# A change to a kernel

A Trainium2 kernel in Tile. Each change is traced through the code before it is run; then its result is given, and at the end why.

## The inputs

From the reference program:

~~~python
D_MODEL = 1024
BATCH = 1
SEQ = 1024
DEPTH = 1
D_MIX = D_MODEL
ATTN_WIDTH = D_MIX // 2
HEAD_DIM = 64
N_HEADS = ATTN_WIDTH // HEAD_DIM
WINDOWS = (128, 512, 2048)
DILATIONS = (1, 4, 16)
BLOCK = 128
PAD_UNIT = max(DILATIONS) * BLOCK
SSM_WIDTH = D_MIX - ATTN_WIDTH
SSM_GROUP = 16
SSM_GROUPS = SSM_WIDTH // SSM_GROUP
SSM_STATE = 64
D_FF = 4 * D_MODEL
PROJ_WIDTH = 3 * ATTN_WIDTH + SSM_WIDTH
EPS = 1e-6
NEG_INF = -1e30
DT_MIN, DT_MAX = 1e-3, 1e-1
kernel_name = "hymba_longnet_s5_hybrid"
_drawn_inputs = setup_inputs
def setup_inputs(seed: int = 0) -> dict:
    key = jax.random.key(seed)
    ks = jax.random.split(key, 20)
    L, G, P, C = DEPTH, SSM_GROUPS, SSM_STATE, SSM_GROUP
    nrm = lambda k, shape, scale: jax.random.normal(k, shape, jnp.float32) * scale
    x = nrm(ks[0], (BATCH, SEQ, D_MODEL), 1.0)
    norm1_g = 1.0 + nrm(ks[1], (L, D_MODEL), 0.02)
    w_in = nrm(ks[2], (L, D_MODEL, PROJ_WIDTH), D_MODEL ** -0.5)
    q_norm_g = 1.0 + nrm(ks[3], (L, HEAD_DIM), 0.02)
    k_norm_g = 1.0 + nrm(ks[4], (L, HEAD_DIM), 0.02)
    ssm_a_re = -0.5 + nrm(ks[5], (L, G, P), 0.01)
    ssm_a_im = math.pi * jnp.arange(P, dtype=jnp.float32)[None, None, :] + nrm(ks[6], (L, G, P), 0.01)
    ssm_log_dt = jax.random.uniform(ks[7], (L, G), jnp.float32, math.log(DT_MIN), math.log(DT_MAX))
    ssm_b_re = nrm(ks[8], (L, G, P, C), (2 * C) ** -0.5)
    ssm_b_im = nrm(ks[9], (L, G, P, C), (2 * C) ** -0.5)
    ssm_c_re = nrm(ks[10], (L, G, C, P), (2 * P) ** -0.5)
    ssm_c_im = nrm(ks[11], (L, G, C, P), (2 * P) ** -0.5)
    ssm_d = nrm(ks[12], (L, G, C), 1.0)
    glu_w = nrm(ks[13], (L, SSM_WIDTH, SSM_WIDTH), SSM_WIDTH ** -0.5)
    glu_b = nrm(ks[14], (L, SSM_WIDTH), 0.01)
    attn_out_norm_g = 1.0 + nrm(ks[15], (L, ATTN_WIDTH), 0.02)
    ssm_out_norm_g = 1.0 + nrm(ks[16], (L, SSM_WIDTH), 0.02)
    w_out = nrm(ks[17], (L, D_MIX, D_MODEL), D_MIX ** -0.5)
    norm2_g = 1.0 + nrm(ks[18], (L, D_MODEL), 0.02)
    k_up, k_down = jax.random.split(ks[19])
    w_mlp_up = nrm(k_up, (L, D_MODEL, D_FF), D_MODEL ** -0.5)
    w_mlp_down = nrm(k_down, (L, D_FF, D_MODEL), D_FF ** -0.5)
    return {"x": x, "norm1_g": norm1_g, "w_in": w_in, "q_norm_g": q_norm_g, "k_norm_g": k_norm_g,
            "ssm_a_re": ssm_a_re, "ssm_a_im": ssm_a_im, "ssm_log_dt": ssm_log_dt,
            "ssm_b_re": ssm_b_re, "ssm_b_im": ssm_b_im, "ssm_c_re": ssm_c_re, "ssm_c_im": ssm_c_im,
            "ssm_d": ssm_d, "glu_w": glu_w, "glu_b": glu_b,
            "attn_out_norm_g": attn_out_norm_g, "ssm_out_norm_g": ssm_out_norm_g,
            "w_out": w_out, "norm2_g": norm2_g, "w_mlp_up": w_mlp_up, "w_mlp_down": w_mlp_down}
def setup_inputs(seed=0):
    import zlib
    import numpy as np
    out = dict(_drawn_inputs(seed))
    spreads = {}
    factors = {'q_norm_g': 4.666,
     'k_norm_g': 5.871,
     'ssm_a_re': 200.0,
     'glu_b': 8.0,
     'attn_out_norm_g': 71.065,
     'ssm_out_norm_g': 69.381,
     'norm2_g': 13.925,
     'ssm_a_im': 25.496,
     'ssm_log_dt': 27.152,
     'ssm_b_re': 35.56,
     'ssm_b_im': 35.84,
     'ssm_c_re': 36.016,
     'ssm_c_im': 35.776}
    for name, (base, spread) in spreads.items():
        noise = np.random.default_rng([zlib.crc32(name.encode()), seed]).standard_normal(out[name].shape)
        drawn = base * np.exp(spread * noise) if base else spread * noise
        out[name] = __import__('jax').numpy.asarray(drawn.astype(out[name].dtype))
    for name, factor in factors.items():
        out[name] = (out[name] * factor).astype(out[name].dtype)
    return out
~~~

## The kernel

This version passes the check below. Parts that the changes do not touch are left out, as marked.

~~~python
import math
from contextlib import ExitStack
import concourse.bass as bass
import concourse.tile as tile
from concourse import mybir
from concourse._compat import with_exitstack
F32 = mybir.dt.float32
F32R = mybir.dt.float32r
AF = mybir.ActivationFunctionType
OP = mybir.AluOpType
AX = mybir.AxisListType
EPS = 1e-6
T = 1024
E_F32 = 2.71828174591064453125
E_FIX = 1.0 - math.log(E_F32)
MAGIC = 12582912.0
TWO_PI_1 = 6.28125
TWO_PI_2 = 1.934051513671875e-03
TWO_PI_3 = 2.0 * math.pi - TWO_PI_1 - TWO_PI_2
GELU_C = 0.044715
GELU_S = math.sqrt(2.0 / math.pi)
PACK, PACK_W = {}, 0
for _n, _s in (("g1", (8,)), ("a_re", (16,)), ("a_im", (16,)), ("ldt", (16,)), ("d_col", (4,)), ("dmask", (16,)),
               ("gmix", (8,)), ("gqk", (2,)), ("glu_bc", (4,)), ("b_re", (16, 16)), ("b_im", (16, 16)),
               ("c_re", (16, 16)), ("c_im", (16, 16)), ("ident", (128,))):
# ... lines 26 to 28 left out
def hybrid_layer_kernel(ctx: ExitStack, tc: tile.TileContext, io: dict, out: bass.AP):
    nc = tc.nc
    PE, ACT, DVE, POOL = nc.tensor, nc.scalar, nc.vector, nc.gpsimd
    consts = ctx.enter_context(tc.tile_pool(name="consts", bufs=1))
    dram = ctx.enter_context(tc.tile_pool(name="dram", bufs=1, space=bass.MemoryType.DRAM))
    rawp = ctx.enter_context(tc.tile_pool(name="rawp", bufs=2))
    wp = ctx.enter_context(tc.tile_pool(name="wp", bufs=5))
    pk = consts.tile([128, PACK_W], F32, name="pack")
    nc.scalar.dma_start(out=pk[:, :8], in_=io["pack"][:, :8])
    prm = {}
    for nm, (o, shp) in PACK.items():
        n = math.prod(shp)
        v = pk[:, o:o + n]
        prm[nm] = v.rearrange("p (a b) -> p a b", b=shp[1]) if len(shp) == 2 else v
    g1, gmix, gqk, ident, glu_bc = (prm[n] for n in ("g1", "gmix", "gqk", "ident", "glu_bc"))
    ebase = consts.tile([128, 16], F32, name="ebase")
    DVE.memset(ebase, E_F32)
    mhalf = consts.tile([128, 16], F32, name="mhalf")
    DVE.memset(mhalf, -0.5)
    ones = consts.tile([128, 1], F32, name="ones")
    DVE.memset(ones, 1.0)
    rstd1 = consts.tile([128, 8], F32, name="rstd1")
    r2 = consts.tile([128, 8], F32, name="r2")
    rsm = consts.tile([128, 8, 2], F32, name="rsm")
    d_u = dram.tile([T, 512], F32, name="d_u")
    d_x = dram.tile([8, 128, 2, 8, 128], F32, name="d_x")
    d_kz = dram.tile([4, 128, 240], F32, name="d_kz")
    d_hz = dram.tile([4, 128, T], F32, name="d_hz")
    d_mix = dram.tile([8, 128, T], F32, name="d_mix")
    d_x2 = [dram.tile([128, 1024], F32, name=f"d_x2{t}") for t in range(8)]
    d_h = [dram.tile([4, 4, 128, 512], F32, name=f"d_h{c}") for c in range(4)]
    def rsqrt(out_, in_, mul, n):
        v = consts.tile([128, 8], F32, tag="rsq", name="rsq", bufs=4)
        POOL.tensor_scalar(v[:, :n], in_, mul, EPS, op0=OP.mult, op1=OP.add)
        POOL.tensor_tensor(out_, v[:, :n], mhalf[:, :n], op=OP.pow)
    def split(h, l, src, eng=DVE):
        ACT.activation(h, src, AF.Copy)
        eng.tensor_tensor(l, src, h.bitcast(F32), op=OP.subtract)
    def split_scaled(h, l, src, scale):
        ACT.activation(h, src, AF.Copy, scale=scale)
        DVE.scalar_tensor_tensor(l, src, scale, h.bitcast(F32), op0=OP.mult, op1=OP.subtract)
    def load_w(name, src, n, c, gains=None, g0=0, raw=None, w=None):
        if w is None:
            w = wp.tile([128, 2, n, c], F32R, tag="w", name=name)
        if raw is None:
            raw = rawp.tile([128, 1024], F32, tag="raw", name=name + "_r")
        rv = raw[:, :n * c].rearrange("p (k c) -> p k c", c=c)
        nc.sync.dma_start(out=rv, in_=src)
        if gains is None:
            split(w[:, 0], w[:, 1], rv)
        else:
            for k in range(n):
                split_scaled(w[:, 0, k], w[:, 1, k], rv[:, k], gains[:, g0 + k:g0 + k + 1])
        return w
    def load_rows(name, src, c, gains):
        return [load_w(f"{name}{i}", src[:, 2 * i:2 * i + 2, :], 2, c, gains, 2 * i) for i in range(4)]
    def mm3(ps, ah, al, bh, bl, start, stop, more=False):
        PE.matmul(ps, lhsT=ah, rhs=bh, start=start, stop=False, skip_group_check=more)
        PE.matmul(ps, lhsT=ah, rhs=bl, start=False, stop=False, skip_group_check=more)
        PE.matmul(ps, lhsT=al, rhs=bh, start=False, stop=stop, skip_group_check=more)
    def cmul(eng, o_r, o_i, a_r, a_i, b_r, b_i, t1, t2, conj=False, eng2=None):
        e2 = eng2 or eng
        eng.tensor_tensor(t1, a_r, b_r, op=OP.mult)
        eng.tensor_tensor(t2, a_i, b_i, op=OP.mult)
        e2.tensor_tensor(o_r, t1, t2, op=OP.add if conj else OP.subtract)
        eng.tensor_tensor(t1, a_r, b_i, op=OP.mult)
        eng.tensor_tensor(t2, a_i, b_r, op=OP.mult)
        e2.tensor_tensor(o_i, t1, t2, op=OP.subtract if conj else OP.add)
    psum = ctx.enter_context(tc.tile_pool(name="psum", bufs=2, space=bass.MemoryType.PSUM))
    big_a = ctx.enter_context(tc.tile_pool(name="big_a", bufs=1, reuse_waits="tile"))
    big_b = []
    def place(n, shape, dtype, name):
        return (big_a if n < 6 else big_b[0]).tile(shape, dtype, tag=f"g{n}", name=name)
    turns = {}
    def place_turn(ns, shape, dtype, name):
        k = turns[ns] = turns.get(ns, -1) + 1
        return place(ns[k % len(ns)], shape, dtype, name)
    def bank(tag, name, bufs=None):
        return psum.tile([128, 512], F32, tag=tag, name=name, bufs=bufs)
    def s_bank(name):
        return bank("s", name, 3)
    def tr_bank(name):
        return bank("tr", name, 2)
    def mm_bank(name):
        return bank("mm", name, 2)
    def po_bank(name):
        return bank("po", name, 1)
    ssm = ExitStack()
    sp = ssm.enter_context(tc.tile_pool(name="sp", bufs=1))
    sp2 = ssm.enter_context(tc.tile_pool(name="sp2", bufs=2))
    def q_tile(shape, name):
        return sp.tile(shape, F32, tag="q", name=name, bufs=4)
    def kv_tiles(p):
        k, v, q0, q1 = (6, 7, 8, 9) if p % 2 else (2, 3, 4, 5)
        return (place(k, [128, 2, T], F32R, "K2"), [place(q, [128, 2, T], F32R, "Qd") for q in (q0, q1)],
                place(v, [128, 8, 2, 128], F32R, "V2"))
    wu = []
    def first_x(t):
        raw = rawp.tile([128, 1024], F32, tag="raw", name="xr")
        nc.sync.dma_start(out=raw, in_=io["x_t"][t])
        xt = place_turn((0, 1), [128, 2, 1024], F32R, "xt")
        split(xt[:, 0], xt[:, 1], raw, POOL if t % 2 else DVE)
        if not wu:
            for i in range(4):
                r = q_tile([128, 1024], f"wu{i}_r")
                w = sp.tile([128, 2, 2, 512], F32R, tag="ec", name="wu", bufs=3) if i == 3 else \
                    sp.tile([128, 2, 2, 512], F32R, tag="U", name="wu", bufs=2) if i else None
                wu.append(load_w(f"wu{i}", io["w_u"][:, 2 * i:2 * i + 2, :], 2, 512, g1, 2 * i, r, w))
        if t == 1:
            nc.scalar.dma_start(out=pk[:, 8:], in_=io["pack"][:, 8:])
        nc.sync.dma_start(out=d_x[t].rearrange("p a k m -> p a (k m)"), in_=xt.bitcast(F32))
        xn = sp2.tile([128, 1024], F32, tag="D", name="xn")
        nc.sync.dma_start(out=xn, in_=io["x"][t * 128:(t + 1) * 128, :])
        ms = sp2.tile([128, 1], F32, tag="ms", name="ms")
        ACT.activation(xn, xn, AF.Square, accum_out=ms)
        r = rstd1[:, t:t + 1]
        rsqrt(r, ms, 1.0 / 1024, 1)
        POOL.tensor_scalar(r2[:, t:t + 1], r, r, 1.0 / 64, op0=OP.mult, op1=OP.mult)
        ps = s_bank("psu")
        xv = xt.rearrange("p a (k m) -> p a k m", k=8)
        for k in range(8):
            mm3(ps, xv[:, 0, k], xv[:, 1, k], wu[k // 2][:, 0, k % 2], wu[k // 2][:, 1, k % 2], k == 0, k == 7)
        us = sp.tile([128, 512], F32, tag="t", name="us", bufs=5)
        ACT.activation(us, ps, AF.Copy, scale=r)
        nc.sync.dma_start(out=d_u[t * 128:(t + 1) * 128, :], in_=us)
        return xt
    def u_turn(q):
        u2 = sp.tile([128, 2, 1024], F32, tag="U", name=f"U{q}", bufs=2)
        ur = u2[:, 0].rearrange("p (t c) -> p t c", t=8)
        nc.sync.dma_start(out=ur, in_=d_u.rearrange("(m t) c -> m t c", t=8)[:, :, 128 * q:128 * q + 128])
        ug = u2[:, 1].rearrange("p (g t c) -> p g t c", g=8, t=8)
        POOL.tensor_scalar(ug, ur.rearrange("p t (g c) -> p g t c", g=8), 1.0, 1.0, op0=OP.mult, op1=OP.mult)
        u = u2[:, 0].rearrange("p (g m) -> p g m", g=8)
        for hb in range(2):
            ps = tr_bank("psut")
            for j in range(4):
                g = 4 * hb + j
                PE.transpose(ps[:, j * 128:(j + 1) * 128], ug[:, g].rearrange("p t c -> p (t c)"), ident)
            dst = u[:, 4 * hb:4 * hb + 4].rearrange("p g m -> p (g m)")
            if hb:
                ACT.activation(dst, ps, AF.Copy)
            else:
                DVE.tensor_copy(dst, ps)
        return u
    S = {}
    def ssm_params():
        def tiny(name):
            return sp.tile([128, 16], F32, name=name)
        def precise_exp(o, x):
            POOL.tensor_tensor(o, ebase, x, op=OP.pow)
            fx = sp2.tile([128, 16], F32, tag="fx", name="fx")
            DVE.scalar_tensor_tensor(fx, x, E_FIX, o, op0=OP.mult, op1=OP.mult)
            DVE.tensor_tensor(o, o, fx, op=OP.add)
# ... lines 182 to 185 left out
        DVE.tensor_tensor(ad, lr, dt, op=OP.mult)
# ... lines 187 to 189 left out
        DVE.tensor_tensor(th, li, dt, op=OP.mult)
        kq = tiny("kq")
        DVE.tensor_scalar(kq, th, 1.0 / (2 * math.pi), MAGIC, op0=OP.mult, op1=OP.add)
        DVE.tensor_scalar(kq, kq, MAGIC, None, op0=OP.subtract)
        for cst in (TWO_PI_1, TWO_PI_2, TWO_PI_3):
            DVE.scalar_tensor_tensor(th, kq, -cst, th, op0=OP.mult, op1=OP.add)
        DVE.tensor_scalar(th, th, 0.25, None, op0=OP.mult)
        zz = tiny("zz")
        DVE.tensor_tensor(zz, th, th, op=OP.mult)
# ... lines 199 to 204 left out
        DVE.tensor_tensor(sn, sn, th, op=OP.mult)
# ... lines 206 to 209 left out
        def dbl(c, s):
            DVE.tensor_tensor(tmp, s, s, op=OP.mult)
            DVE.scalar_tensor_tensor(s, s, 2.0, c, op0=OP.mult, op1=OP.mult)
            DVE.tensor_scalar(c, tmp, -2.0, 1.0, op0=OP.mult, op1=OP.add)
        dbl(cs, sn)
        dbl(cs, sn)
        pw = sp.tile([128, 2, 9, 16], F32, name="apow")
# ... lines 217 to 220 left out
        for _ in range(3):
            dbl(cs, sn)
        ph = sp.tile([128, 2, 7, 16], F32, name="ph")
# ... lines 224 to 228 left out
        for lo, n in ((1, 1), (2, 2), (4, 4)):
            t1 = sp2.tile([128, 4, 16], F32, tag="pw1", name="pw1")[:, :n]
            t2 = sp2.tile([128, 4, 16], F32, tag="pw2", name="pw2")[:, :n]
            br = pw[:, 0, lo:lo + 1].to_broadcast([128, n, 16])
            bi = pw[:, 1, lo:lo + 1].to_broadcast([128, n, 16])
            cmul(DVE, pw[:, 0, lo + 1:lo + 1 + n], pw[:, 1, lo + 1:lo + 1 + n],
                 pw[:, 0, 1:1 + n], pw[:, 1, 1:1 + n], br, bi, t1, t2)
        rpw = sp.tile([128, 2, 8, 16], F32, name="rpow")
        for d in range(8):
            POOL.tensor_scalar(rpw[:, :, d], pw[:, :, 7 - d], 1.0, 1.0, op0=OP.mult, op1=OP.mult)
        rho = tiny("rho")
        DVE.tensor_tensor(rho, mag, mag, op=OP.mult)
        DVE.tensor_tensor(rho, rho, rho, op=OP.mult)
        DVE.tensor_tensor(rho, rho, rho, op=OP.mult)
        den = tiny("den")
        DVE.tensor_tensor(den, lr, lr, op=OP.mult)
        DVE.tensor_tensor(tmp, li, li, op=OP.mult)
        DVE.tensor_tensor(den, den, tmp, op=OP.add)
# ... lines 247 to 251 left out
        DVE.tensor_tensor(cr, cr, den, op=OP.mult)
        DVE.tensor_tensor(ci, ci, den, op=OP.mult)
        bb = sp.tile([128, 2, 16, 16], F32, name="bb")
        t1 = sp.tile([128, 512], F32, tag="t", name="s1", bufs=5)[:, :256].rearrange("p (a c) -> p a c", c=16)
        t2 = sp.tile([128, 512], F32, tag="t", name="s2", bufs=5)[:, :256].rearrange("p (a c) -> p a c", c=16)
        cmul(DVE, bb[:, 0], bb[:, 1], cr[:, :, None].to_broadcast([128, 16, 16]),
             ci[:, :, None].to_broadcast([128, 16, 16]), prm["b_re"], prm["b_im"], t1, t2)
        nci = sp.tile([128, 16, 16], F32, name="nci")
        DVE.tensor_scalar(nci, prm["c_im"], -1.0, None, op0=OP.mult)
        S.update(pw=pw, rpw=rpw, ph=ph, rho=rho, bb=bb, nci=nci)
    def ssm_tables(q):
        pq = slice(4 * q, 4 * q + 4)
        pw, bb = S["pw"], S["bb"]
        ec = sp.tile([128, 2, 1024], F32, tag="ec", name="ec", bufs=3)
        Et = ec[:, 0].rearrange("p (r a m) -> p r a m", r=2, a=4)
        POOL.memset(Et[:, 0, :, 0], 1.0)
        POOL.memset(Et[:, 1, :, 0], 0.0)
        for j in range(7):
            n = 1 << j
            v1 = sp.tile([128, 512], F32, tag="t", name="s1", bufs=5)[:, :4 * n].rearrange("p (a n) -> p a n", a=4)
            v2 = sp.tile([128, 512], F32, tag="t", name="s2", bufs=5)[:, :4 * n].rearrange("p (a n) -> p a n", a=4)
# ... lines 273 to 276 left out
        sh = [128, 4, 8, 16]
        ca = ec[:, 1].rearrange("p (r a d c) -> p r a d c", r=2, a=4, d=8)
        v1 = sp.tile([128, 512], F32, tag="t", name="s1", bufs=5).rearrange("p (a d c) -> p a d c", a=4, d=8)
        v2 = sp.tile([128, 512], F32, tag="t", name="s2", bufs=5).rearrange("p (a d c) -> p a d c", a=4, d=8)
# ... lines 281 to 285 left out
        bj = sp.tile([128, 2, 4, 8, 16], F32, tag="bj", name="bj", bufs=1)
        v1 = sp.tile([128, 512], F32, tag="t", name="s1", bufs=5).rearrange("p (a d c) -> p a d c", a=4, d=8)
        v2 = sp.tile([128, 512], F32, tag="t", name="s2", bufs=5).rearrange("p (a d c) -> p a d c", a=4, d=8)
# ... lines 289 to 291 left out
        bt = sp.tile([128, 2, 4, 128], F32, tag="bt", name="bt", bufs=3)
        for ri in range(2):
            ps = po_bank("psbt")
            for a in range(4):
                PE.transpose(ps[:, a * 128:(a + 1) * 128], bj[:, ri, a].rearrange("p d c -> p (d c)"), ident)
            ACT.activation(bt[:, ri].rearrange("p a m -> p (a m)"), ps, AF.Copy)
        bbd = sp.tile([128, 2, 4, 32], F32, tag="bbd", name="bbd", bufs=2)
        POOL.memset(bbd, 0.0)
# ... lines 300 to 302 left out
        psk = po_bank("psk")
        for a in range(4):
            rows = slice(a * 32, (a + 1) * 32)
            lh = [bbd[:, ri, a, :] for ri in range(2)]
            PE.matmul(psk[rows, 0:16], lhsT=lh[0], rhs=prm["c_re"][:, 4 * q + a, :], start=True, stop=False)
            PE.matmul(psk[rows, 0:16], lhsT=lh[1], rhs=S["nci"][:, 4 * q + a, :], start=False, stop=True)
            for ri in range(2):
                PE.matmul(psk[rows, 16:128], lhsT=lh[ri], rhs=ca[:, ri, a, 0:7, :].rearrange("p d c -> p (d c)"),
                          start=ri == 0, stop=ri == 1)
        kp = sp.tile([128, 240], F32, tag="kp", name="kp")
        POOL.memset(kp[:, 0:112], 0.0)
        DVE.scalar_tensor_tensor(kp[:, 112:128], prm["dmask"], prm["d_col"][:, q:q + 1], psk[:, 0:16],
                                 op0=OP.mult, op1=OP.add)
        DVE.tensor_copy(kp[:, 128:240], psk[:, 16:128])
        nc.sync.dma_start(out=d_kz[q], in_=kp)
        return Et, ca, bt
    def ssm_main(q, u, Et, ca, bt):
        D = sp2.tile([128, 8, 128], F32, tag="D", name="D")
        kzq = d_kz[q].rearrange("(g c) n -> c g n", c=16)
        for j in range(8):
            nc.sync.dma_start(out=D[j * 16:j * 16 + 16], in_=kzq[:, :, (7 - j) * 16:(7 - j) * 16 + 128])
        psb = [s_bank(f"psb{ri}").rearrange("p (a m) -> p a m", a=4) for ri in range(2)]
        for ri in range(2):
            for a in range(4):
                for g in range(2):
                    PE.matmul(psb[ri][g * 64:g * 64 + 64, a, :], lhsT=bt[:, ri, a, g * 64:g * 64 + 64],
                              rhs=u[:, 2 * a + g, :], start=True, stop=True)
        bw = q_tile([128, 2, 4, 128], "bw")
        def tmps():
            return (sp.tile([128, 512], F32, tag="t", name="s1", bufs=5).rearrange("p (a m) -> p a m", a=4),
                    sp.tile([128, 512], F32, tag="t", name="s2", bufs=5).rearrange("p (a m) -> p a m", a=4))
        v1, v2 = tmps()
        DVE.tensor_tensor(v1, Et[:, 0], psb[0], op=OP.mult)
        DVE.tensor_tensor(v2, Et[:, 1], psb[1], op=OP.mult)
        DVE.tensor_tensor(bw[:, 0], v1, v2, op=OP.add)
        v1, v2 = tmps()
        DVE.tensor_tensor(v1, Et[:, 0], psb[1], op=OP.mult)
        DVE.tensor_tensor(v2, Et[:, 1], psb[0], op=OP.mult)
        DVE.tensor_tensor(bw[:, 1], v1, v2, op=OP.subtract)
        for ri in range(2):
            for a in range(4):
                DVE.tensor_tensor_scan(bw[:, ri, a, :], S["rho"][:, 4 * q + a:4 * q + a + 1].to_broadcast([128, 128]),
                                       bw[:, ri, a, :], 0.0, OP.mult, OP.add)
        X = q_tile([128, 2, 4, 128], "X")
        POOL.memset(X[:, :, :, 0], 0.0)
        e_r, e_i, w_r, w_i = Et[:, 0, :, 0:127], Et[:, 1, :, 0:127], bw[:, 0, :, 0:127], bw[:, 1, :, 0:127]
        v1, v2 = [v[:, :, 0:127] for v in tmps()]
        DVE.tensor_tensor(v1, e_r, w_r, op=OP.mult)
        POOL.tensor_tensor(v2, e_i, w_i, op=OP.mult)
        DVE.tensor_tensor(X[:, 0, :, 1:128], v1, v2, op=OP.subtract)
        v1, v2 = [v[:, :, 0:127] for v in tmps()]
        DVE.tensor_tensor(v1, e_r, w_i, op=OP.mult)
        POOL.tensor_tensor(v2, e_i, w_r, op=OP.mult)
        DVE.tensor_tensor(X[:, 1, :, 1:128], v1, v2, op=OP.add)
        yield
        psy = [s_bank(f"psy{s}").rearrange("p (a n) -> p a n", a=4) for s in range(2)]
        for a in range(4):
            for s in range(2):
                PE.matmul(psy[s][:, a], lhsT=u[:, 2 * a + s, :], rhs=D[:, 2 * a + s, :], start=True, stop=False)
            for ri in range(2):
                for s in range(2):
                    PE.matmul(psy[s][:, a], lhsT=X[s * 64:s * 64 + 64, ri, a, :],
                              rhs=ca[s * 64:s * 64 + 64, ri, a].rearrange("p d c -> p (d c)"),
                              start=False, stop=ri == 1)
        z2 = q_tile([128, 8, 128], "z2")
        for s in range(2):
            yv = psy[s].rearrange("p a n -> p (a n)")
            ga = sp.tile([128, 512], F32, tag="t", name="ga", bufs=5)
            ACT.activation(ga, yv, AF.Square)
            POOL.tensor_scalar(ga, ga, GELU_C, 1.0, op0=OP.mult, op1=OP.add)
            DVE.tensor_tensor(ga, ga, yv, op=OP.mult)
            ACT.activation(ga, ga, AF.Tanh, scale=GELU_S)
            for a in range(4):
                g = 2 * a + s
                DVE.scalar_tensor_tensor(z2[:, :, g * 16:g * 16 + 16],
                                         ga[:, a * 128:(a + 1) * 128].rearrange("p (t c) -> p t c", c=16), 1.0,
                                         psy[s][:, a].rearrange("p (t c) -> p t c", c=16),
                                         op0=OP.add, op1=OP.mult)
        yield
        hz = q_tile([128, T], "hz")
        hv = hz.rearrange("p (m t) -> p t m", t=8)
        for hb in range(2):
            ps = tr_bank("pszt")
            for j in range(4):
                PE.transpose(ps[:, j * 128:(j + 1) * 128], z2[:, 4 * hb + j, :], ident)
            ACT.activation(hv[:, 4 * hb:4 * hb + 4, :], ps.rearrange("p (t m) -> p t m", t=4), AF.Copy, scale=0.25)
        nc.sync.dma_start(out=d_hz[q], in_=hz)
    def qkv(p, small, res):
        w = load_rows(f"wq{p}_", io["w_qkv"][p], 384, g1) if p else None
        K2, Qd, V2 = kv_tiles(p)
        res.update(K2=K2, Qd=Qd, V2=V2)
        def turn(t, qd):
            pt = tr_bank("pst").rearrange("p (h m) -> p h m", h=4)
            for h in range(4):
                PE.transpose(pt[:, h], qd[:, h].rearrange("p a e -> p (a e)"), ident)
            tt = slice(t * 128, (t + 1) * 128)
            split_scaled(Qd[0][:, :, tt], Qd[1][:, :, tt], pt[:, 0:2], gqk[:, 0:1])
            ACT.activation(K2[:, :, tt], pt[:, 2:4], AF.Copy, scale=gqk[:, 1:2])
            DVE.scalar_tensor_tensor(K2[64:128, :, tt], pt[64:128, 2:4], gqk[64:128, 1:2],
                                     K2[64:128, :, tt].bitcast(F32), op0=OP.mult, op1=OP.subtract)
        pend = ahead = None
        for t in range(8):
            if p == 0:
                xt = ahead or first_x(t)
                ahead = first_x(t + 1) if t < 7 else None
                w = w or [load_w(f"wq0_{i}", io["w_qkv"][0, :, 2 * i:2 * i + 2, :], 2, 384, g1, 2 * i,
                                 q_tile([128, 1024], "wq0_r")) for i in range(4)]
            else:
                xt = place_turn((0, 1), [128, 2, 1024], F32R, "xt")
                POOL.dma_start(out=xt, in_=d_x[t].rearrange("p a k m -> p a (k m)"))
            xv = xt.rearrange("p a (k m) -> p a k m", k=8)
            ps = mm_bank("psq")
            for k in range(8):
                mm3(ps[:, :384], xv[:, 0, k], xv[:, 1, k], w[k // 2][:, 0, k % 2], w[k // 2][:, 1, k % 2],
                    k == 0, k == 7)
                if k == 3:
                    yield 1.96
                    if pend:
                        turn(*pend)
            sq = small("x2", [128, 256], "sq")
            ACT.activation(sq, ps[:, :256], AF.Square)
            f = small("f", [128, 4], "f")
            DVE.reduce_sum(f, sq.rearrange("p (h e) -> p h e", e=64), axis=AX.X)
            rsqrt(f, f, r2[:, t:t + 1], 4)
            POOL.tensor_scalar(f, f, rstd1[:, t:t + 1], 1.0, op0=OP.mult, op1=OP.mult)
            qd = small("t", [128, 4, 2, 64], "qd")
            pv = ps[:, :256].rearrange("p (h e) -> p h e", e=64)
            DVE.tensor_tensor(qd, pv[:, :, None, :].to_broadcast([128, 4, 2, 64]),
                              f[:, :, None, None].to_broadcast([128, 4, 2, 64]), op=OP.mult)
            vps = ps[:, 256:384].rearrange("p (h e) -> p h e", h=2)
            vt = V2[:, t].rearrange("p h e -> p (h e)")
            vl = vt[:, 64:192].rearrange("p (h e) -> p h e", h=2)
            vh = bass.AP(tensor=vt.tensor, offset=vt.offset, ap=[vt.ap[0], [192, 2], [1, 64]])
            ACT.activation(vh, vps, AF.Copy, scale=rstd1[:, t:t + 1])
            DVE.scalar_tensor_tensor(vl, vps, rstd1[:, t:t + 1], vh.bitcast(F32), op0=OP.mult, op1=OP.subtract)
            pend = (t, qd)
            yield 2.39
        turn(*pend)
    def mix_scale(a, tiles):
        for t in tiles:
            pn = tr_bank("psn")
            PE.matmul(pn[:, 0:1], lhsT=ssq[:, a, t * 128:(t + 1) * 128], rhs=ones, start=True, stop=True)
            vs = part("vs", [128, 1], "vs")
            DVE.tensor_copy(vs, pn[:, 0:1])
            rsqrt(rsm[:, t, a:a + 1], vs, 1.0 / 512, 1)
    def attn(p, K2, Qd, V2):
        at = {}
        def scores(i, h):
            P, cost = [], 0
            sp_ = place_turn((13, 14), [128, 2, T], F32, "s")
            for b in (2 * i, 2 * i + 1):
                n = 128 * (b + 1)
                s = sp_[:, b % 2]
                mn = part("mn", [128, 2], "mn")
                edges = [(0, min(n, 512))] + ([(512, n)] if n > 512 else [])
                for c, (c0, c1) in enumerate(edges):
                    ps = s_bank("pss")
                    cw = max(256, c1 - c0)
                    cost += cw / 1200
# ... lines 462 to 464 left out
                    DVE.tensor_tensor_reduce(s[:, c0:c1], ps[:, :c1 - c0], bias[:, T - n + c0:T - n + c1], -0.125,
                                             1e30 if c == 0 else mn[:, 0:1], OP.add, OP.min, mn[:, c:c + 1])
                dn = part("dn", [128, 1], "dn")
                ACT.activation(s[:, :n], s[:, :n], AF.Exp, bias=mn[:, len(edges) - 1:len(edges)], scale=-1.0,
                               accum_out=dn)
                DVE.reciprocal(dn, dn)
                POOL.tensor_scalar(s[:, :n], s[:, :n], dn, 1.0, op0=OP.mult, op1=OP.mult)
                P.append(s)
            return P, cost
        def weigh(i, h, P):
            nb = 2 * (i + 1)
            po = po_bank("pso")
            def turn(k0, kn):
                pt = place_turn((10, 11, 12), [128, 2, 4, 256], F32R, "pt")
                for j in range(2):
                    b = 2 * i + j
                    vb = min(kn, b + 1 - k0)
                    ps = tr_bank("psp")
                    for kb in range(vb):
                        PE.transpose(ps[:, kb * 128:(kb + 1) * 128],
                                     P[j][:, (k0 + kb) * 128:(k0 + kb + 1) * 128], ident)
                    pv = ps[:, :vb * 128].rearrange("p (k m) -> p k m", m=128)
                    split(pt[:, 0, :vb, j * 128:j * 128 + 128], pt[:, 1, :vb, j * 128:j * 128 + 128], pv)
                    if vb < kn:
                        POOL.memset(pt[:, :, vb, j * 128:j * 128 + 128].bitcast(F32), 0.0)
                return pt
            def mix(k0, kn, pt):
                for kb in range(kn):
                    for a in range(2):
                        PE.matmul(po[:, :256], lhsT=V2[:, k0 + kb, h, :], rhs=pt[:, a, kb, :],
                                  start=k0 + kb == 0 and a == 0, stop=k0 + kb == nb - 1 and a == 1)
            pend = None
            for k0 in range(0, nb, 4):
                kn = min(4, nb - k0)
                pt = turn(k0, kn)
                yield kn * 0.21
                if pend:
                    mix(*pend)
                    yield pend[1] * 0.213
                pend = (k0, kn, pt)
            mix(*pend)
            if h == 0:
                at[i] = part("x2", [128, 256], "at")
# ... lines 508 to 511 left out
            DVE.tensor_tensor(at[i][hi], po[hi, :256], tm[hi], op=OP.add)
            yield pend[1] * 0.213
            if h == 0:
                return
            nc.sync.dma_start(out=d_mix[p, :, 256 * i:256 * i + 256], in_=at[i])
            cols = slice(256 * i, 256 * i + 256)
            if p == 0:
                ACT.activation(ssq[:, 0, cols], at[i], AF.Square)
            else:
                sq = part("xs", [128, 256], "sqa")
                ACT.activation(sq, at[i], AF.Square)
                POOL.tensor_tensor(ssq[:, 0, cols], ssq[:, 0, cols], sq, op=OP.add)
            if p == 3:
                if i:
                    mix_scale(0, (2 * i - 2, 2 * i - 1))
        pend = None
        for i in range(4):
            for h in range(2):
                P, cost = scores(i, h)
                yield cost
                if pend:
                    yield from weigh(*pend)
                pend = (i, h, P)
        yield from weigh(*pend)
    def weave(a, b, na, nb):
        fa = fb = 0.0
        a, b = iter(a), iter(b)
        while fa < 1 or fb < 1:
            if fa <= fb and fa < 1 or fb >= 1:
                v = next(a, None)
                fa = 1 if v is None else min(fa + v / na, 0.9999)
            else:
                v = next(b, None)
                fb = 1 if v is None else min(fb + v / nb, 0.9999)
    prev, tabs, U = {}, [], []
    def small0(tag, shape, name):
        return sp2.tile(shape, F32, tag=f"qkv_{tag}", name=name, bufs=1 if name == "sq" else 2)
    proj = qkv(0, small0, prev)
    main = {}
    for step in ("p p P p p p p p p T0 p p p p T1 p p p p t0 t1 m0 T2 m1 m0 m0 t2 m2 m1 m1 T3 t3 m3 m2 m2 m3 m3").split():
        if step == "p":
            next(proj)
        elif step == "P":
            ssm_params()
        elif step[0] == "T":
            tabs.append(ssm_tables(int(step[1])))
        elif step[0] == "t":
            U.append(u_turn(int(step[1])))
        elif step[0] == "m":
            q = int(step[1])
            if q not in main:
                main[q] = ssm_main(q, U[q], *tabs[q])
            next(main[q], None)
    assert next(proj, None) is None
    ssm.close()
    big_b.append(ctx.enter_context(tc.tile_pool(name="big_b", bufs=1, reuse_waits="tile")))
    parts = ctx.enter_context(tc.tile_pool(name="parts", bufs=4, reuse_waits="tile"))
    def part(tag, shape, name):
        return parts.tile(shape, F32, tag=tag, name=name, bufs=3 if tag == "t" else 1 if tag == "g" else 4)
    def half(tag, name):
        return part(tag, [128, 512], name)
    bias = part("g", [128, T], "bias")
    nc.sync.dma_start(out=bias, in_=io["bias"])
    ssq = place(15, [128, 2, T], F32, "ssq")
    def glu():
        gbh = consts.tile([128, 4], F32, name="gbh")
        POOL.tensor_scalar(gbh, glu_bc, 0.5, 1.0, op0=OP.mult, op1=OP.mult)
        wg = [load_w(f"wg{i}", io["glu_wp"][:, 2 * i:2 * i + 2, :], 2, 512) for i in range(2)]
        for hb in range(2):
            hc = slice(hb * 512, hb * 512 + 512)
            hzt = place(2 + hb, [128, 4, 512], F32, "hzt")
            zs = [place(n, [128, 4, 512], F32R, "zs") for n in (4, 5)]
            for i in range(2):
                nc.sync.dma_start(out=hzt[:, 2 * i:2 * i + 2],
                                  in_=d_hz[2 * i:2 * i + 2, :, hc].rearrange("k p m -> p k m"))
                split(zs[0][:, 2 * i:2 * i + 2], zs[1][:, 2 * i:2 * i + 2], hzt[:, 2 * i:2 * i + 2])
            for fo in range(4):
                ps = mm_bank("psg")
                cc = slice(fo * 128, fo * 128 + 128)
                for k in range(4):
# ... lines 592 to 597 left out
                if fo == 0:
                    ACT.activation(ssq[:, 1, hc], ga, AF.Square)
                else:
                    sq = half("xs", "sqg")
                    ACT.activation(sq, ga, AF.Square)
# ... lines 603 to 606 left out
    for p in range(1, 4):
        cur = {}
        weave(attn(p - 1, **prev), qkv(p, part, cur), 24.5, 34.8)
        prev = cur
    XB, TB = 2, 3
    PB, RQ = 1, POOL
    B11, B21, B22, T1, T2, T4, T3 = range(7)
    XT = {B11: (0, 1), B21: (2, 3), B22: (4, 5), T1: (8, 6), T2: (7, 9), T3: (10, 11), T4: (12, 13)}
    XC = {}
    MIX = {(0, 1): B11, (1, 1): B21, (0, 0): B22, (1, 0): T1}
    turned = {}
    def operand(i):
        if i not in XC:
            XC[i] = [place(n, [128, 4, 4, 128], F32R, f"X{i}") for n in XT[i]]
        return XC[i]
    def mixed(t, a):
        return [x[:, t // 2] for x in operand(MIX[t % 2, a])]
    def load_mix(t, a):
        mx = rawp.tile([128, 1024], F32, tag="raw", name="mx")[:, :512].rearrange("p (k m) -> p k m", k=4)
        nc.sync.dma_start(out=mx, in_=d_mix[4 * a:4 * a + 4, :, t * 128:(t + 1) * 128].rearrange("k p m -> p k m"))
        split(*mixed(t, a), mx)
    def load_wo(ch, a):
        return [load_w(f"wo{ch}{a}_{i}", io["w_o"][ch, :, 4 * a + 2 * i:4 * a + 2 * i + 2, :], 2, 512, gmix, 4 * a + 2 * i,
                       w=place(14, [128, 2, 2, 512], F32R, "wo") if (ch, a, i) == (1, 0, 1) else None) for i in range(2)]
    def out_part(ps, t, a, w, xc):
        mh, ml = mixed(t, a)
        for k in range(4):
            mm3(ps, mh[:, k], ml[:, k], w[k // 2][:, 0, k % 2], w[k // 2][:, 1, k % 2], k == 0, k == 3)
        DVE.scalar_tensor_tensor(xc, ps, rsm[:, t, a:a + 1], xc, op0=OP.mult, op1=OP.add)
    def out_ssm():
        w = load_wo(0, 1)
        for t in TORDER:
            load_mix(t, 1)
            if t == 3:
                mix_scale(1, range(4, 8))
            xc = half("x2", "x2")
            nc.sync.dma_start(out=xc, in_=io["x"][t * 128:(t + 1) * 128, :512])
            out_part(mm_bank("pso2"), t, 1, w, xc)
            nc.sync.dma_start(out=d_x2[t][:, :512], in_=xc)
            yield 2.56
    def tail():
        yield from glu()
        yield from out_ssm()
    MS = 1
    TORDER = (0, 2, 1, 3, 4, 6, 5, 7)
    weave(attn(3, **prev), tail(), 24.5, 45)
    if True:
        g2b = part("g", [128, 1024], "g2b")
        nc.sync.dma_start(out=g2b, in_=io["g2b"])
        w00, w11, w10 = load_wo(0, 0), load_wo(1, 1), load_wo(1, 0)
        banks = [s_bank, s_bank, s_bank, po_bank] * 6
        def out_tile(t):
            load_mix(t, 0)
# ... lines 660 to 662 left out
            nc.sync.dma_start(out=xc[0], in_=d_x2[t][:, :512])
            nc.sync.dma_start(out=xc[1], in_=io["x"][t * 128:(t + 1) * 128, 512:])
            out_part(banks.pop()("pso2"), t, 1, w11, xc[1])
            out_part(banks.pop()("pso2"), t, 0, w00, xc[0])
            out_part(banks.pop()("pso2"), t, 0, w10, xc[1])
            xsn = [half("xs", "xsn") for _ in range(2)]
            m2 = part("f", [128, 2], "m2")
            for ch in range(2):
                nc.sync.dma_start(out=d_x2[t][:, ch * 512:ch * 512 + 512], in_=xc[ch])
                ACT.activation(xsn[ch], xc[ch], AF.Square, scale=1.0 / 32, accum_out=m2[:, ch:ch + 1])
            rs2 = part("mn", [128, 1], "rs2")
            POOL.tensor_scalar(rs2, m2[:, 0:1], m2[:, 1:2], EPS, op0=OP.add, op1=OP.add)
            POOL.tensor_tensor(rs2, rs2, mhalf[:, :1], op=OP.pow)
            return t, xc, xsn, rs2
        def turn_tile(t, xc, xsn, rs2):
            pts = []
            for kh in range(2):
                DVE.scalar_tensor_tensor(xsn[kh], xc[kh], rs2, g2b[:, kh * 512:kh * 512 + 512], op0=OP.mult, op1=OP.mult)
                pt = (mm_bank if t % 2 else tr_bank)("psx")
                for j in range(4):
                    PE.transpose(pt[:, j * 128:(j + 1) * 128], xsn[kh][:, j * 128:j * 128 + 128], ident)
                pts.append(pt)
            turned[t] = pts
            if t % 2:
                operands(t // 2, *turned[t - 1], *turned[t])
        def operands(j, b11, b21, b12, b22):
            def put(slot, src, eng=DVE):
                split(*[x[:, j] for x in operand(slot)], src.rearrange("p (k m) -> p k m", k=4), eng)
            def diff(name, a, b):
                o = half("t", name)
                DVE.tensor_tensor(o, a, b, op=OP.subtract)
                return o
            b11s = half("t", "b11s")
            put(B11, b11)
            ACT.activation(b11s, b11, AF.Copy)
            t1 = diff("t1", b12, b11s)
            t2 = diff("t2", b22, t1)
            t4 = diff("t4", b21, t2)
            put(B21, b21)
            put(B22, b22)
            put(T1, t1, POOL)
            put(T3, diff("t3", t2, b11s), POOL)
            put(T2, t2, POOL)
            put(T4, t4)
        done = None
# ... lines 708 to 713 left out
    def l_banks(name):
        return [tr_bank(name), tr_bank(name), mm_bank(name), mm_bank(name)]
    def r_banks(name):
        return [s_bank(name), s_bank(name), s_bank(name), po_bank(name)]
    def up_proj(blk):
        raw = []
        for kh in range(2):
            r = rawp.tile([128, 1024], F32, tag="raw", name=f"wm{blk}_{kh}")
            nc.sync.dma_start(out=r, in_=io["w_up"][blk, :, kh])
            raw.append(r)
        a11, a21 = raw[0][:, :512], raw[0][:, 512:]
        a12, a22 = raw[1][:, :512], raw[1][:, 512:]
        def prod(ps, src, slot, start):
            u = half_unit()
            split(u[:, 0], u[:, 1], src)
            for k in range(4):
                cc = slice(k * 128, k * 128 + 128)
                mm3(ps, u[:, 0, cc], u[:, 1, cc], XC[slot][0][:, :, k], XC[slot][1][:, :, k],
                    start and k == 0, k == 3, not start)
        def stage(tag, ps=None):
            st = half(tag, "st")
            if ps is not None:
                ACT.activation(st, ps, AF.Copy)
            return st
        def hidden(st, ps, quad):
            if ps is not None:
                DVE.tensor_tensor(st, st, ps, op=OP.add)
                ACT.activation(st, st, AF.Relu)
            ACT.activation(st, st, AF.Square)
            if quad is not None:
                POOL.dma_start(out=d_h[blk // 4][blk % 4, quad], in_=st)
        z = tr_bank("psz")
        prod(z, a12, B21, True)
        yield
        x = s_bank("psx")
        prod(x, a11, B11, True)
        c11 = stage("t", x)
        hidden(c11, z, 0)
        yield
        DVE.tensor_tensor(a21, a21, a22, op=OP.add)
        y = mm_bank("psy")
        prod(y, a21, T1, True)
        c22 = stage("x2", y)
        yield
        DVE.tensor_tensor(a21, a21, a11, op=OP.subtract)
        prod(x, a21, T2, False)
        c12 = stage("xs", x)
        yield
        DVE.tensor_tensor(a12, a12, a21, op=OP.subtract)
# ... lines 763 to 765 left out
        DVE.tensor_tensor(a11, a22, a21, op=OP.subtract)
        prod(x, a11, T3, False)
        hidden(c22, x, 3)
        DVE.tensor_tensor(c12, c12, c22, op=OP.add)
        POOL.dma_start(out=d_h[blk // 4][blk % 4, 2], in_=c12)
# ... lines 771 to 776 left out
    def staggered(gens):
        prev = None
        for g in gens:
            next(g)
            if prev is not None:
                for _ in prev:
                    pass
            for _ in range(5):
                next(g)
            prev = g
        for _ in prev:
            pass
    halves = []
    def half_unit():
        if not halves:
            u = wp.tile([128, 2, 2, 512], F32R, tag="w", name="wu")
            halves.extend((u[:, 1], u[:, 0]))
        return halves.pop()
    NB, STEP0 = 4, 2
    x2 = []
    def down_proj(c):
        blks = slice(NB * c, NB * c + NB)
        def quads(tags, name, sa, sb):
            q = [place(n, [128, NB, 512], F32, f"{name}_{c}") for n in tags]
            step = STEP0 if c == 0 else NB
            for n in range(0, NB, step):
                for o, src in zip(q, (sa, sb)):
                    nc.sync.dma_start(out=o[:, n:n + step], in_=src[:, n:n + step])
            return q
        def hq(i):
            return d_h[c][:, i].rearrange("b p m -> p b m")
        def wq(kh, dh):
            return io["w_down"][blks, :, kh, dh * 512:dh * 512 + 512].rearrange("b p m -> p b m")
        def prod(ps, a, b, start, presum=()):
            for n in range(NB // 2):
# ... lines 812 to 814 left out
                ua = wp.tile([128, 2, 2, 512], F32R, tag="w", name="ua")
                split(ua[:, 0], ua[:, 1], a[:, sl])
                ub = wp.tile([128, 2, 2, 512], F32R, tag="w", name="ub")
                split(ub[:, 0], ub[:, 1], b[:, sl])
                for pos in range(4):
                    pp = slice(pos * 128, pos * 128 + 128)
                    for f in range(2):
                        mm3(ps[pos], ua[:, 0, f, pp], ua[:, 1, f, pp], ub[:, 0, f], ub[:, 1, f],
                            start and n == 0 and f == 0, n == NB // 2 - 1 and f == 1, not start)
        def gather(ps, th, dh, last=False):
            for pos in range(4):
                t = 2 * pos + th
                cc = slice(dh * 512, dh * 512 + 512)
                DVE.tensor_tensor(x2[t][:, cc], x2[t][:, cc], ps[pos], op=OP.add)
                if last and c == 16 // NB - 1:
                    nc.sync.dma_start(out=out[t * 128:(t + 1) * 128, cc], in_=x2[t][:, cc])
        SUB = OP.subtract
# ... lines 832 to 864 left out
    WE = POOL
    staggered([up_proj(b) for b in range(16)] + [down_proj(c) for c in range(16 // NB)])
def _layout(inputs):
    import numpy as np
    c = np.ascontiguousarray
    I = {k: np.asarray(v) for k, v in inputs.items()}
# ... lines 871 to 873 left out
    def kp(w):
        return w.reshape(w.shape[0] // 128, 128, w.shape[1]).transpose(1, 0, 2)
# ... lines 876 to 883 left out
    def col(v):
        return v.reshape(-1, 128).T
    a["g1"] = col(I["norm1_g"][0])
    a["g2b"] = np.tile(I["norm2_g"][0], (128, 1))
    a["gmix"] = col(np.concatenate([I["attn_out_norm_g"][0], I["ssm_out_norm_g"][0]]))
    a["gqk"] = np.stack([np.tile(I["q_norm_g"][0], 2), np.tile(I["k_norm_g"][0], 2)], axis=1)
    a["glu_bc"] = col(I["glu_b"][0])
    def st(v):
        return v.reshape((16, 128) + v.shape[2:]).swapaxes(0, 1)
# ... lines 893 to 901 left out
    a["dmask"] = np.tile(np.eye(16, dtype=np.float32), (8, 1))
# ... lines 903 to 907 left out
def kernel(**inputs):
# ... lines 909 to 912 left out
    arrays, io = {}, {}
    for name, a in _layout(inputs).items():
        arrays[f"in_{name}_dram"] = a
        io[name] = nc.dram_tensor(f"in_{name}_dram", a.shape, mybir.dt.from_np(a.dtype), kind="ExternalInput").ap()
    out = nc.dram_tensor("out_0_dram", (T, 1024), mybir.dt.from_np(_np.dtype("float32")), kind="ExternalOutput").ap()
# ... lines 918 to 922 left out
~~~

## The check

Each version is built for the chip and then run in the instruction-level simulator with its race detector on. The run must end, and the outputs must be finite and agree with the reference within bounds. A version can fail by a data race, a semaphore race, a deadlock, NaN or inf, wrong values, a read of memory that it has not written, or a refusal by the build. The simulator fills memory that was never written with NaN and refuses most reads of bytes that still belong to an earlier tile. Tile gives a tile its slot at its first write; tiles of one tag take their slots in the order in which the code first writes them, while other ready work may be reordered; a deadlock over slots is found when the kernel is built. The race detector takes semaphore waits and drains, with what follows from them, as order. Queue order serves between TensorE's matmuls and transposes, except in the row-tile case below; on another engine it does not order a compute instruction's write after an earlier compute instruction's read, whatever the distance. It also counts as data races, when nothing orders them, two engines on one PSUM bank and 32-partition quadrant, reads included; two matmuls from different row tiles of one tiling mode into one bank and quadrant; and two Pool instructions in which different Q7 cores both read or both write the same 16 partitions, the cores being counted from each operand's start partition. A wait on an engine's compute instruction covers its earlier compute instructions. Most reads of SBUF or PSUM bytes last written under another tensor's name are refused, padding included.

## Change 1, to the kernel above

~~~diff
--- before.py
+++ after.py
@@ -123,11 +123,12 @@
         return (place(k, [128, 2, T], F32R, "K2"), [place(q, [128, 2, T], F32R, "Qd") for q in (q0, q1)],
                 place(v, [128, 8, 2, 128], F32R, "V2"))
     wu = []
+    XP = 1
     def first_x(t):
         raw = rawp.tile([128, 1024], F32, tag="raw", name="xr")
         nc.sync.dma_start(out=raw, in_=io["x_t"][t])
         xt = place_turn((0, 1), [128, 2, 1024], F32R, "xt")
-        split(xt[:, 0], xt[:, 1], raw, POOL if t % 2 else DVE)
+        split(xt[:, 0], xt[:, 1], raw, POOL if t % 2 and XP else DVE)
         if not wu:
             for i in range(4):
                 r = q_tile([128, 1024], f"wu{i}_r")
@@ -387,6 +388,7 @@
                 PE.transpose(ps[:, j * 128:(j + 1) * 128], z2[:, 4 * hb + j, :], ident)
             ACT.activation(hv[:, 4 * hb:4 * hb + 4, :], ps.rearrange("p (t m) -> p t m", t=4), AF.Copy, scale=0.25)
         nc.sync.dma_start(out=d_hz[q], in_=hz)
+    AH = 0
     def qkv(p, small, res):
         w = load_rows(f"wq{p}_", io["w_qkv"][p], 384, g1) if p else None
         K2, Qd, V2 = kv_tiles(p)
@@ -404,7 +406,7 @@
         for t in range(8):
             if p == 0:
                 xt = ahead or first_x(t)
-                ahead = first_x(t + 1) if t < 7 else None
+                ahead = first_x(t + 1) if t < AH else None
                 w = w or [load_w(f"wq0_{i}", io["w_qkv"][0, :, 2 * i:2 * i + 2, :], 2, 384, g1, 2 * i,
                                  q_tile([128, 1024], "wq0_r")) for i in range(4)]
             else:
~~~

### Trace

1. The diff, hunk by hunk.
- Hunk 1: adds `XP = 1`; the engine of the `split` in `first_x` becomes `POOL if t % 2 and XP else DVE`. Touches `xt` (tags g0/g1) and `raw`.
- Hunk 2: adds `AH = 0` before `qkv`.
- Hunk 3: `ahead = first_x(t + 1) if t < AH else None`. Moves `first_x(t+1)` one trip later for p=0. Touches tags raw, g0/g1, U, ec, w, D, ms, t, rsq, PSUM tag s, `rstd1`, `r2`, `d_x`, `d_u`, and the load of `pk[:, 8:]`.

2. Hunk 1. `t % 2 and XP` gives 1 for odd t and 0 for even t, so POOL and DVE are chosen as before.

3. Hunk 3, trip by trip. `t < 0` is never true, so `ahead` stays None and `xt = ahead or first_x(t)` calls `first_x(t)` at the top of trip t. Each trip has two yields, `yield 1.96` at k == 3 and `yield 2.39`. Trip t starts at p number 2t+1. The string holds 2+6+4+4 = 16 p steps; the closing `next(proj, None)` runs `turn(*pend)` and ends. The yield count is unchanged.
Position of each call in the program:
- before: p1 holds `first_x(0)` and `first_x(1)`, p3 holds `first_x(2)`, p13 holds `first_x(7)`.
- after: p1 holds `first_x(0)`, p3 `first_x(1)`, p9 `first_x(4)`, p15 `first_x(7)`.

4. What does `first_x(1)` write that others read?
`if t == 1: nc.scalar.dma_start(out=pk[:, 8:], in_=io["pack"][:, 8:])`
The only other printed write of `pk` is `nc.scalar.dma_start(out=pk[:, :8], ...)`, which covers g1 alone. By the PACK list, columns from 8 on hold a_re, a_im, ldt, d_col, dmask, gmix, gqk, glu_bc, b_re, b_im, c_re, c_im and ident. The offset arithmetic is in lines 26 to 28, left out; the slice `pk[:, o:o + n]` and g1's size 8 fit this split.

5. Is anything in `pk[:, 8:]` read before p3? The string opens `p p P p`.
- p1: `first_x(0)` reads `g1` only, in `load_w` for `wu`; the `wq0` loads read `g1`; matmuls k = 0..3 follow.
- p2: `pend` is None, so no `turn`. Matmuls k = 4..7, `sq`, `f`, `qd`, V2 read `r2[:, 0:1]` and `rstd1[:, 0:1]`, both written in `first_x(0)`.
- P: `ssm_params` runs `cmul(DVE, bb[:, 0], bb[:, 1], ..., prm["b_re"], prm["b_im"], t1, t2)` and `DVE.tensor_scalar(nci, prm["c_im"], -1.0, None, op0=OP.mult)`.
- p3: `first_x(1)` issues the load of `pk[:, 8:]`.
The lines that define `lr`, `li`, `dt` (within 182 to 185) are left out; the two printed reads suffice.

6. Following that order. Before the change the DMA stood in p1, ahead of P, so the DVE reads followed the write. After it, the reads of b_re, b_im and c_im stand in the program before the only write of those columns. Tile derives dependencies from the access history in program order: the reads see no earlier writer of those columns, and the DMA becomes a write after read, placed behind them. The tile `pk` has its slot since the `pk[:, :8]` write, so no slot wait holds the reads back. DVE therefore reads bytes of `pk` that the kernel has never written, on every schedule. The values would be NaN fill and would run into `bb`, `nci`, `bt`, `d_kz` and the SSM half of the output; the unwritten read itself is met earlier than any of that.

7. Other readers of `pk[:, 8:]`. `turn(0, qd)` reads `ident` and `gqk` at p4, after the yield in trip 1, hence after the load in p3. `ssm_tables(0)` comes after p8. Both follow the write.

8. `rstd1`, `r2`, `d_u`. Trip t reads column t after `first_x(t)` wrote it at the trip's top. `u_turn(0)` at step t0 follows p16, and `first_x(7)` wrote the last rows of `d_u` at p15.

9. Slots. Tag q has 4: the four `wu{i}_r` are read by their splits in `first_x(0)`, then the four `wq0_r` take the slots. Tag ec has 3: `wu[3]`, T0, T1; `wu[3]` is last read at p15, before T2 asks. Tag U has 2: `wu[1]`, `wu[2]` are released after p15, before t0 and t1. Tag w holds `wu[0]` plus four `wq0` tiles, 5 of 5. `xt` alternates g0, g1; trip 2 reuses g0 after trip 0's matmuls, which precede it in the program. No cycle arises, and no allocation grows.

10. Weighing. Slots and the remaining moved writes close. One fault is certain on every schedule: `ssm_params` at step P reads `pk[:, 8:]` before `first_x(1)` loads it. NaN in the SSM tables would follow from it, later. The forecast is a failure by a read of memory never written.

Verdict before the run: it reads memory that it has not written, or goes out of bounds (chance of passing: 3 in 100).

### Result

The version read memory that it had not written, or went out of bounds.

~~~text
RuntimeError: Attempt to read data for sbuf tensor pack_66 (id: 6) accessed memory that's uninitialized
~~~

## Trying a fix

Steps 5 and 6 found this fault: the message's `pack_66` is the tile `pk`, uninitialized in columns from 8 on when `ssm_params` reads them. The load must precede step P; `first_x(0)` at p1 supplies that and keeps `AH = 0`.

~~~diff
--- before.py
+++ after.py
@@ -136,5 +136,5 @@
                     sp.tile([128, 2, 2, 512], F32R, tag="U", name="wu", bufs=2) if i else None
                 wu.append(load_w(f"wu{i}", io["w_u"][:, 2 * i:2 * i + 2, :], 2, 512, g1, 2 * i, r, w))
-        if t == 1:
+        if t == 0:
             nc.scalar.dma_start(out=pk[:, 8:], in_=io["pack"][:, 8:])
         nc.sync.dma_start(out=d_x[t].rearrange("p a k m -> p a (k m)"), in_=xt.bitcast(F32))
~~~

With `t == 0` the load stands in p1, ahead of P and of every printed reader of those columns, so the reads wait for the DMA. It still runs once, into bytes disjoint from `pk[:, :8]`, and takes no slot or space. The remaining risk is the moved `first_x` calls: a slot cycle or a second fault hidden by the first. The counts for tags q, w, U, ec and g0/g1 show none, so a pass is likely. Chance of passing: 92 in 100.

The patched version passed the check.

The pass confirms that loading `pk[:, 8:]` in `first_x(0)` removes the unwritten read, and that the build finds no slot deadlock with `AH = 0`; the patched version was not run on a chip. The patch cures the fault and gives up no part of the change. The message itself gives no columns. Placing the load beside the one for `pk[:, :8]` would also mend it (not run).

## Why change 1 failed

A read placed in program order before the only write of its bytes gets no dependency on that write and meets unwritten memory; the rule comes from the code and the message. Before the change, `ahead = first_x(t + 1) if t < 7` put the load in the first `p` step, which protected these reads. A chip would be harmed too: by the code's order the SSM parameters would be computed from leftover SBUF bytes.

The trace in hindsight. Steps 5 and 6 decided it, and they hold. Step 4 took the column offsets from the `PACK` list, the arithmetic being left out; the message fits it, though it gives no columns. Step 5 left the definitions of `lr`, `li` and `dt` unread; one of them may be the read that stopped the run, which the message does not say. The failing run already settles step 9: the kernel was built, so no slot deadlock arose, and the patched version was built too. The NaN path of step 6 is not run.

To carry over. When a prefetch or look-ahead is switched off, list the one-time loads guarded by an index inside the moved call, here `if t == 1:`. Check that each still precedes, in program order, the first reader of those bytes.
